# A change to a kernel

A Trainium2 kernel in raw Bass. Each change is traced through the code before it is run; then its result is given, and at the end why.

## The inputs

From the reference program:

~~~python
D_MODEL = 1024
BATCH = 1
SEQ = 256
DEPTH = 2
GRID_W = 64
CTX_LEN = 256
ROPE_BASE = 10000.0
LN_EPS = 1e-5
DEEPNORM_ALPHA = (2 * DEPTH) ** 0.25
DEEPNORM_BETA = (8 * DEPTH) ** -0.25
N_EVEN = (DEPTH + 1) // 2
N_ODD = DEPTH // 2
H_A = 4
DK_A = D_MODEL // 8
DV_A = D_MODEL // 8
CHUNK_A = 128
RET_EXP_FWD = 5.0
RET_EXP_BWD = 5.5
H_B = 4
DK_B = D_MODEL // 16
DV_B = D_MODEL // 8
GLA_RANK = 16
GLA_TAU = 16.0
CHUNK_B = 64
AB_SPLITS = (H_A * DK_A, H_A * DK_A, H_A * DV_A, H_A * DV_A,
             H_B * DK_B, H_B * DK_B, H_B * DV_B, H_B * DV_B, GLA_RANK, GLA_RANK)
AB_IN = sum(AB_SPLITS)
AB_OUT = H_A * DV_A + H_B * DV_B
H_C = 8
DH_C = D_MODEL // 16
DV_C = 2 * DH_C
Q_BLOCK = 128
C_SPLITS = (H_C * 2 * DH_C, H_C * 2 * DH_C, H_C * DV_C)
C_IN = sum(C_SPLITS)
C_OUT = H_C * DV_C
LAMBDA_STD = 0.1
N_GROUPS = 4
EXPERTS_PER_GROUP = 8
N_EXPERTS = N_GROUPS * EXPERTS_PER_GROUP
TOP_K_EXPERT = 2
D_EXPERT = D_MODEL // 2
MOE_BLOCK = 128
N_ODD_2 = DEPTH // 2
def setup_inputs(seed=0):
    out = dict(first_inputs(seed))
    for name, value in second_inputs(seed + 1).items():
        if name != "x":
            out[name + "_2"] = value
    return out
def setup_inputs(seed=0):
    import zlib
    import numpy as np
    out = dict(_drawn_inputs(seed))
    spreads = {}
    factors = {'ada_b': 7.418,
     'ln1_b': 3.44,
     'ln2_b': 3.356,
     'ab_w_lr_f': 7.678,
     'ab_b_lr_f': 24.279,
     'ab_w_lr_b': 6.684,
     'ab_b_lr_b': 8.0,
     'ab_gn_a': 8.0,
     'ab_gn_b': 8.0,
     'c_lq1': 7.359,
     'c_lk1': 6.981,
     'c_lq2': 8.0,
     'c_lk2': 6.637,
     'c_subln_g': 8.0,
     'moe_b_grp': 8.0,
     'moe_b_rexp': 8.0,
     'ctx_2': 4.907,
     'a_q_ln_g_2': 8.0,
     'a_kv_ln_g_2': 8.0,
     'a_w_uq_2': 2.962,
     'a_w_uk_2': 3.304,
     'a_q_norm_g_2': 8.0,
     'a_k_norm_g_2': 8.0,
     'b_conf_dw_b_2': 8.0,
     'b_conf_ln_g_2': 42.873,
     'b_conf_ln_b_2': 119.047,
     'norm2_g_2': 5.653}
    for name, (base, spread) in spreads.items():
        noise = np.random.default_rng([zlib.crc32(name.encode()), seed]).standard_normal(out[name].shape)
        drawn = base * np.exp(spread * noise) if base else spread * noise
        out[name] = jnp.asarray(drawn.astype(out[name].dtype))
    for name, factor in factors.items():
        out[name] = (out[name] * factor).astype(out[name].dtype)
    return out
~~~

## The kernel

This version passes the check below. Parts that the changes do not touch are left out, as marked.

~~~python
from contextlib import ExitStack
import math
import numpy as np
import concourse.bass as bass
from concourse import mybir
from concourse.alu_op_type import AluOpType as ALU
F32 = mybir.dt.float32
BF16 = mybir.dt.bfloat16
I32 = mybir.dt.int32
U32 = mybir.dt.uint32
ACT = mybir.ActivationFunctionType
# ... lines 12 to 17 stand in the diff
R = 6
SLOT = 2048
# ... lines 20 to 25 left out
NE = NG * EPG
# ... lines 27 to 79 left out
class Count:
    def __init__(self, sem):
        self.sem, self.base, self.total = sem, 0, 0
    def up(self, times=1):
        self.total += times
        return self.sem
    def at(self, k):
        return self.base + k
def dims(ap, *free):
# ... lines 89 to 101 stand in the diff
        def count(name):
            c = Count(ctx.enter_context(nc.semaphore(name)))
            self.counts.append(c)
            return c
        self.bank = [ctx.enter_context(nc.psum_tensor(f"bank{i}", [P, 512], F32)) for i in range(8)]
        self.ring = sb("ring", R * SLOT)
        self.xres = sb("xres", 4 * D)
        self.mod = sb("mod", 6 * D)
        self.actT = sb("actT", KT * T)
        self.misc = sb("misc", 5 * P)
        self.scx = sb("scx", KT * P)
        self.cols = sb("cols", 64)
        self.stat = sb("stat", 512)
        self.pw = sb("pw", 64)
        self.arena = sb("arena", ARENA)
        self.ident = self.misc[:, 0:P]
        self.before = self.misc[:, P:2 * P]
        self.ones = self.misc[:, 2 * P:3 * P]
# ... lines 120 to 126 stand in the diff
        self.dve_done = count("dve_done")
        self.pool_done = count("pool_done")
        self.params_in = count("params_in")
        self.dve_chain = count("dve_chain")
        self.act_chain = count("act_chain")
        self.pool_chain = count("pool_chain")
# ... lines 133 to 144 stand in the diff
        return self.nc.Block(no_gpsimd_drain=True)
    def linker(self, eng, chain):
        def link(ins):
            ins.then_inc(chain.up(), 1)
            eng.wait_ge(chain.sem, chain.total)
        return link
    def plan(self, src, k, n):
        self.W.append((src, k, n))
    def plan_linear(self, w, n0, n1, width=512, ks=4):
        kt = w.shape[0] // P
        for c in range(n0, n1, width):
            e = min(c + width, n1)
# ... lines 157 to 191 stand in the diff
        with self.stage() as block:
            @block.tensor
            def _(pe):
                g0 = 0
                for ci, (ns, tiles, ncols) in enumerate(chunks):
                    kts = sum(self.W[self.used + j][1] for j in range(ns))
                    kt = 0
                    for j in range(ns):
                        self.arrived(pe, self.used)
                        sl, kk = self.slot(self.used), self.W[self.used][1]
                        for n, m in enumerate(tiles):
                            bank = groups[g0 + n][2]
                            earlier = [q for q in range(g0) if groups[q][2] == bank]
                            if j == 0 and earlier:
                                pe.wait_ge(*out_of(earlier[-1]))
# ... lines 207 to 213 left out
                        else:
                            mm.then_inc(self.weights_used.up(), 1)
                            self.frees(self.used, self.weights_used)
                        kt += kk
                        self.used += 1
# ... lines 219 to 229 stand in the diff
                    if on_act:
                        act.wait_ge(self.pe_done.sem, self.pe_done.at(g + 1))
                        nc.scalar.activation(dest(ci, m), self.bank[bank][:, 0:chunks[ci][2]],
# ... lines 233 to 248 stand in the diff
        groups = [(t, g, 4 if 4 * g + 4 <= nb else nb - 4 * g) for t in range(nt) for g in range(G)]
        assert len(groups) <= 8
        with self.stage() as block:
# ... lines 252 to 255 left out
            @block.vector
# ... lines 257 to 262 stand in the diff
                    dst, bank = taken(dve, n)
                    nc.vector.tensor_scalar(dst, bank, scale, None, ALU.mult)
            @block.scalar
            def _(act):
                for n in range(0, len(groups), 2):
                    dst, bank = taken(act, n)
                    nc.scalar.activation(dst, bank, ACT.Copy, scale=scale)
# ... lines 270 to 317 left out
    def st_add_norm(self, y, nt, i_gate, g_row, b_row, buf, finish=None):
        nc = self.nc
        with self.stage() as block:
            @block.gpsimd
            def _(pool):
                self.load_params(pool, [(buf[:, 0:D], rows_to_all(g_row, D)), (buf[:, D:2 * D], rows_to_all(b_row, D))])
                self.rstd(pool, nt, self.dve_done.at(1))
# ... lines 325 to 330 stand in the diff
                for t in range(nt):
# ... lines 332 to 340 left out
                dve.wait_ge(self.params_in.sem, self.params_in.at(32))
                for t in range(nt):
                    ins = nc.vector.tensor_tensor(self.x_tile(t), self.x_tile(t), buf[:, 0:D], ALU.mult)
# ... lines 344 to 387 stand in the diff
# ... lines 388 to 395 left out
    def mixer_ab(self):
        nc, I = self.nc, self.I
        O, VA, G, QKB, VB, LRT, QBT, XX = 0, 4096, 6144, 10240, 12288, 14336, 14848, 16896
# ... lines 399 to 403 left out
        def dest(c, t):
# ... lines 405 to 412 stand in the diff
            def _(pool):
                self.load_params(pool, [(A(rope_at, 512).rearrange("p (t n) -> p t n", t=2),
                                         I["k_rope_a"].rearrange("(t p) n -> p t n", p=P))])
            @block.tensor
            def _(pe):
                self.arrived(pe, self.used)
                sl = self.slot(self.used)
# ... lines 420 to 425 left out
                for t in range(4):
                    for q in range(4):
                        mm = nc.tensor.transpose(self.bank[1 + t][:, q * P:(q + 1) * P],
                                                 A(QKB + t * 512 + q * P, P), self.ident)
# ... lines 430 to 436 stand in the diff
                nc.scalar.activation(self.arena[0:32, LRT:LRT + 512], self.bank[0][0:32, :], ACT.Copy)
# ... lines 438 to 441 left out
            def _(dve):
                link = self.linker(dve, self.dve_chain)
                dve.wait_ge(self.params_in.sem, self.params_in.at(16))
# ... lines 445 to 452 left out
            def _(pool):
                self.load_params(pool, [(A(TAB[2 * i], 2048), I["k_ret"][:, 2048 * i:2048 * (i + 1)]) for i in range(2)])
# ... lines 455 to 496 left out
            def _(act):
                for h in range(4):
                    act.wait_ge(self.sem["mix_done"].sem, self.sem["mix_done"].at(h + 1))
                    nc.scalar.activation(dims(A(O + h * P, 1), [D, 4], [1, P]), self.bank[6 + h % 2][:, :],
                                         ACT.Copy).then_inc(self.act_done.up(), 1)
        LA, GT = XX, XX + 2048
        QD, KD, KTT, KTOK = XX + 3200, XX + 4224, XX + 5248, XX + 6272
# ... lines 504 to 514 left out
            def _(pe):
                pe.wait_ge(self.params_in.sem, self.params_in.at(80))
                for t in range(4):
                    nc.tensor.matmul(self.bank[t][:, :], self.arena[0:32, LRT + t * P:LRT + (t + 1) * P],
                                     wlr(slice(0, 32), 0, 512), start=True, stop=True).then_inc(self.pe_done.up(), 1)
# ... lines 520 to 532 left out
            def _(act):
                act.wait_ge(self.dve_done.sem, self.dve_done.at(1))
                nc.scalar.activation(self.actT[:, 0:2048], self.actT[:, 0:2048], ACT.Exp, scale=-1.0).then_inc(self.act_done.up(), 1)
                act.wait_ge(self.act_done.sem, self.act_done.at(1))
                nc.scalar.activation(self.actT[:, 0:2048], self.actT[:, 0:2048], ACT.Ln, bias=1.0).then_inc(self.act_done.up(), 1)
# ... lines 538 to 544 left out
            def _(pool):
                self.load_params(pool, [(A(GN, 512), rows_to_all(I["ab_gn_a"][0], 512)), (A(GN + 512, 512), rows_to_all(I["ab_gn_b"][0], 512))])
                self.rstd(pool, 32, self.dve_done.at(1))
            @block.scalar
            def _(act):
                nc.scalar.activation(A(XX + 1024, 4096), A(G, 4096), ACT.Silu).then_inc(self.act_done.up(), 1)
# ... lines 551 to 575 left out
    def gla_pair(self, pair, at):
        nc, A = self.nc, self.A
        QT, KTb = at["QBT"] + pair * T, at["QBT"] + 2 * T + pair * T
        LA, GT, QD, KD, KTT, KTOK = at["LA"], at["GT"], at["QD"], at["KD"], at["KTT"], at["KTOK"]
        actT = self.actT
# ... lines 581 to 689 left out
    def plan_experts(self, layer):
        for p in range(NE // 2):
            for src, k, n in self.pair_sources(layer, p):
                self.plan(src, k, n)
# ... lines 694 to 707 left out
        nc, I, A, misc = self.nc, self.I, self.A, self.misc
# ... lines 709 to 824 left out
    def experts(self, layer, nt, part):
        nc, A, bank, sm = self.nc, self.A, self.bank, self.sem
        YS, Q, PW, PK, XS, SG, HH, HT, RS, WT = MOE_BUFFERS
        Y = 0
        PAIRS = NE // 2
# ... lines 830 to 846 left out
        with self.stage() as block:
# ... lines 848 to 856 left out
            def _(pe):
                pe.wait_ge(sm["pick_ready"].sem, sm["pick_ready"].at(1))
                gather_pair().then_inc(sm["gather_done"].up(), 1)
            @block.scalar
            def _(act):
                act.wait_ge(sm["gather_done"].sem, sm["gather_done"].at(1))
                take_tokens().then_inc(sm["xs_ready"].up(), 1)
        with self.stage() as block:
# ... lines 865 to 875 left out
# ... lines 876 to 890 stand in the diff
# ... lines 891 to 893 left out
                last = self.pair_sources(layer, PAIRS - 1)
# ... lines 895 to 909 stand in the diff
# ... lines 910 to 981 left out
            def _(pe):
                for n in range(2 * nt):
                    nc.tensor.matmul(bank[n][:, :], A(Q + n // 2 * P, P), A(YS + n % 2 * 512, 512),
                                     start=True, stop=True).then_inc(self.pe_done.up(), 1)
            @block.vector
            def _(dve):
                for n in range(2 * nt):
                    dve.wait_ge(self.pe_done.sem, self.pe_done.at(n + 1))
                    y = A(Y + n * 512, 512)
                    nc.vector.tensor_tensor(y, y, bank[n][:, :], ALU.add)
# ... lines 992 to 1016 left out
        nc, A, bank = self.nc, self.A, self.bank
# ... lines 1018 to 1127 left out
    def st_attention(self, n, ncomp, operands, value, scale, dv, out_at, P0, lam=None):
        nc, A, sm, bank = self.nc, self.A, self.sem, self.bank
# ... lines 1130 to 1230 left out
    def st_unmix(self, buf):
        nc = self.nc
        with self.stage() as block:
            @block.gpsimd
# ... lines 1235 to 1240 stand in the diff
                nc.vector.tensor_copy(self.xres[:, 0:2 * D], buf)
    def mixer_c(self):
        nc, I, A = self.nc, self.I, self.A
        QR, K, V, QT, KTT, O, XX = 0, 2048, 6144, 10240, 12288, 16384, 18432
        self.st_transpose(lambda t: A(t * D, D), 4, self.put_mixed, self.modulated(lambda t: A(t * D, D), 0))
        self.st_unmix(A(0, 2048))
# ... lines 1247 to 1254 stand in the diff
            @block.gpsimd
            def _(pool):
# ... lines 1257 to 1262 stand in the diff
                dve.wait_ge(self.params_in.sem, self.params_in.at(80))
# ... lines 1264 to 1273 left out
                dve.wait_ge(self.act_done.sem, self.act_done.at(1))
                nc.vector.scalar_tensor_tensor(A(LAM, 8), A(LAM, 8), LAM_INIT, A(LAM + 8, 8), ALU.add, ALU.subtract)
            @block.scalar
            def _(act):
                act.wait_ge(self.dve_done.sem, self.dve_done.at(1))
                nc.scalar.activation(A(LAM, 16), A(LAM, 16), ACT.Exp).then_inc(self.act_done.up(), 1)
# ... lines 1280 to 1290 left out
            def _(pool):
                self.load_params(pool, [(A(GN, D), rows_to_all(I["c_subln_g"][0], D))])
                self.rstd(pool, 16, self.dve_done.at(1))
# ... lines 1294 to 1307 left out
    def st_rms_mod(self, src, z, nt, g_row, i_shift, G):
        nc, A = self.nc, self.A
        with self.stage() as block:
            @block.gpsimd
            def _(pool):
                self.load_params(pool, [(A(G, D), rows_to_all(g_row, D))])
                self.rstd(pool, nt, self.dve_done.at(1))
            @block.vector
            def _(dve):
                link = self.linker(dve, self.dve_chain)
# ... lines 1318 to 1323 stand in the diff
                for t in range(nt):
# ... lines 1325 to 1328 left out
    def st_add(self, y, nt, i_gate):
        nc = self.nc
        with self.stage() as block:
# ... lines 1332 to 1337 stand in the diff
                for t in range(nt):
                    nc.vector.tensor_tensor(self.x_tile(t), self.x_tile(t), y(t), ALU.add)
    def st_group_rms(self, rows, G, g_row, width, more=None):
        nc, A = self.nc, self.A
        n = len(rows)
        with self.stage() as block:
            @block.gpsimd
            def _(pool):
                self.load_params(pool, [(A(G, width), rows_to_all(g_row, width))])
                self.rstd(pool, n, self.dve_done.at(1))
            @block.vector
            def _(dve):
                link = self.linker(dve, self.dve_chain)
                self.moments(link, lambda i: [rows[i]], n, RMS_EPS, False).then_inc(self.dve_done.up(), 1)
                dve.wait_ge(self.params_in.sem, self.params_in.at(16))
# ... lines 1353 to 1355 left out
    def mixer_mla(self):
        nc, I, A = self.nc, self.I, self.A
        CQ, KV, UF, CQT, CKT, QM, KM, VM = 0, 768, 1920, 2944, 3712, 4736, 6272, 9344
        QT, KTT, FT, O, XX = 11392, 13440, 17536, 19584, 20608
        Z = 0
        with self.stage() as block:
            @block.gpsimd
            def _(pool):
                self.load_params(pool, [(self.arena[0:64, Z + t * D:Z + (t + 1) * D],
# ... lines 1365 to 1370 stand in the diff
        self.st_linear(lambda m, k: self.actT[:, k * T + m * P:k * T + m * P + P],
# ... lines 1372 to 1377 left out
        self.st_linear(lambda m, k: A(CQT + k * SEQ + m * P, P), [(1, [0, 1], 384)] * 2, lambda c, t: A(QM + 768 * t + 384 * c, 384))
# ... lines 1379 to 1384 stand in the diff
                    nc.vector.tensor_copy(dims(A(KM + 768 * t, 1), [96, 8], [1, 64]), dims(A(XX + 512 * t, 1), [64, 8], [1, 64]))
                    nc.vector.tensor_copy(dims(A(KM + 768 * t + 64, 1), [96, 8], [1, 32]), dims(A(KV + 288 * t + 256, 1), [0, 8], [1, 32]))
# ... lines 1387 to 1391 left out
            def _(pool):
                self.load_params(pool, [(A(XX, 128).rearrange("p (t n) -> p t n", t=2), I["k_rope_m"].rearrange("(t p) n -> p t n", p=P)),
                                        (A(DT, 1024), I["k_dft_tok"]), (A(DC, 256), I["k_dft_ch"])])
# ... lines 1395 to 1435 left out
        I, H = self.I, 256
# ... lines 1437 to 1443 left out
    def ffn(self, l):
        nc, I, A, bank, sm = self.nc, self.I, self.A, self.bank, self.sem
# ... lines 1446 to 1451 left out
        with self.stage() as block:
            @block.tensor
            def _(pe):
# ... lines 1455 to 1482 left out
                for j in range(n):
                    if j + 1 < n:
                        gateup(j + 1)
# ... lines 1486 to 1492 stand in the diff
# ... lines 1493 to 1495 left out
                    nc.scalar.activation(A(SG + 512 * (j % 2), 512), bank[2 * (j % 2)][:, :], ACT.Silu).then_inc(silu_done.up(), 1)
            @block.vector
            def _(dve):
                link = self.linker(dve, self.dve_chain)
                for j in range(n):
# ... lines 1501 to 1503 left out
# ... lines 1504 to 1509 stand in the diff
                nc.vector.tensor_tensor(self.xres[:, 0:2 * D], self.xres[:, 0:2 * D], A(TMP, 2048), ALU.add)
    def mixer_conv(self):
        nc, I, A, bank, actT = self.nc, self.I, self.A, self.bank, self.actT
# ... lines 1513 to 1517 left out
        rows = [("b_conf_dw_2", 31), ("b_sc_dw_2", 3), ("b_conf_dw_b_2", 1), ("b_conf_ln_g_2", 1), ("b_conf_ln_b_2", 1)]
        with self.stage() as block:
            @block.tensor
            def _(pe):
# ... lines 1522 to 1535 left out
                pe.wait_ge(self.params_in.sem, self.params_in.at(80))
                for c in range(4):
                    mm = nc.tensor.transpose(bank[6][:, 64 * c:64 * c + 37], self.arena[0:37, RW + c * P:RW + (c + 1) * P], self.ident[0:37, 0:37])
# ... lines 1539 to 1545 stand in the diff
                for name, k in rows:
                    src = I[name][0] if k > 1 else I[name]
# ... lines 1548 to 1551 left out
            def _(act):
                for j in range(0, 10, 2):
                    act.wait_ge(self.pe_done.sem, self.pe_done.at(j + 1))
                    nc.scalar.activation(A(U + 512 * j, 512), bank[j % 6][:, :], ACT.Sigmoid if j == 2 else ACT.Copy).then_inc(self.act_done.up(), 1)
# ... lines 1556 to 1565 left out
        with self.stage() as block:
# ... lines 1567 to 1611 left out
            def _(act):
                act.wait_ge(self.dve_done.sem, self.dve_done.at(3))
                nc.scalar.activation(A(CV, 1024), A(CV, 1024), ACT.Sqrt).then_inc(self.act_done.up(), 1)
# ... lines 1615 to 1619 left out
# ... lines 1620 to 1636 stand in the diff
        self.plan_linear(I["a_w_uq_2"][0].rearrange("r h d -> r (h d)"), 0, 768, width=384)
        self.plan_linear(I["a_w_uk_2"][0].rearrange("r h d -> r (h d)"), 0, 512)
# ... lines 1639 to 1683 stand in the diff
# ... lines 1684 to 1686 left out
    I = {n: nc.dram_tensor(n, a.shape, mybir.dt.from_np(a.dtype), kind="ExternalInput").ap() for n, a in arrays.items()}
# ... lines 1688 to 1691 left out
~~~

## The check

Each version is built for the chip and then run in the instruction-level simulator with its race detector on. The run must end, and the outputs must be finite and agree with the reference within bounds. A version can fail by a data race, a semaphore race, a deadlock, NaN or inf, wrong values, a read of memory that it has not written, or a refusal by the build. The simulator fills memory that was never written with NaN and refuses most reads of bytes that still belong to an earlier tile.

## Change 1, to the kernel above

~~~diff
--- before.py
+++ after.py
@@ -12,6 +12,10 @@
 AX_X = mybir.AxisListType.X
 P = 128
 D = 1024
+AB_CHUNKS = [[0, 1, 2, 3]] * 7
+AB_ROUNDS = [(0, 1), (0, 2), (1, 0), (1, 1), (1, 2), (2, 0), (2, 1)]
+C_CHUNKS = [[0, 1]] * 2 + [[0, 1, 2, 3]] * 4
+C_ROUNDS = [(2, 2), (3, 0), (3, 1), (3, 2)]
 KT = D // P
 SEQ = 256
 T = 2 * SEQ
@@ -89,13 +93,13 @@
     return bass.AP(tensor=ap.tensor, offset=ap.offset, ap=[list(ap.ap[0])] + [list(f) for f in free])
 def rows_to_all(ap_row, n):
     return bass.AP(tensor=ap_row.tensor, offset=ap_row.offset, ap=[[0, P], [1, n]])
-def build_program(nc, I, out, debug=None):
+def build_program(nc, I, out):
     ctx = ExitStack()
     with ctx:
-        Program(nc, ctx, I, out, debug).run()
+        Program(nc, ctx, I, out).run()
 class Program:
-    def __init__(self, nc, ctx, I, out, debug):
-        self.nc, self.I, self.out, self.debug = nc, I, out, debug
+    def __init__(self, nc, ctx, I, out):
+        self.nc, self.I, self.out = nc, I, out
         def sb(name, n, dt=F32, p=P):
             return ctx.enter_context(nc.sbuf_tensor(name, [p, n], dt))
         self.counts = []
@@ -120,7 +124,6 @@
         self.iota = self.misc[:, 3 * P:4 * P]
         self.mean_of = self.misc[:, 4 * P:5 * P]
         self.loaded = [ctx.enter_context(nc.semaphore(f"loaded{i}")) for i in range(R)]
-        self.freed = {}
         self.weights_used = count("weights_used")
         self.pe_done = count("pe_done")
         self.act_done = count("act_done")
@@ -133,12 +136,17 @@
         self.sem = {n: count(n) for n in (
             "silu_done", "h_ready", "gather_done", "xs_ready", "pick_ready",
             "weigh_ready", "turned", "turn_out", "ys_ready", "sum_done", "added", "exp_done", "max_done",
+            "vec_in", "bias_in", "x_in", "mods_in", "ada_bias", "ada_done", "ada_added", "ada_stored",
             "score_done", "h_turned", "hT_ready", "pieces_used", "gateup_done", "down_done", "mix_done", "aT_ready", "o_out", "o_done", "stored", "ov_loaded")}
         self.ov = [([ctx.enter_context(nc.semaphore(f"ov{l}_weights{j}")) for j in range(6)],
                     *(ctx.enter_context(nc.semaphore(f"ov{l}_{n}")) for n in ("pe", "act", "dve", "slots_free"))) for l in range(2)]
         self.W = []
         self.sent = 0
         self.used = 0
+        self.place = []
+        self.slot_loads = [0] * R
+        self.released = [(s, None, 0) for s in range(R)]
+        self.mods = nc.dram_tensor("mods_scratch", (4 * 2 * 6 * D,), F32).ap()
     def stage(self):
         for c in self.counts:
             c.base = c.total
@@ -157,35 +165,43 @@
             for k in range(0, kt, ks):
                 kk = min(ks, kt - k)
                 self.plan(w[k * P:(k + kk) * P, c:e].rearrange("(k p) n -> p k n", p=P), kk, e - c)
+    def assign(self, upto):
+        while len(self.place) < min(upto, len(self.W)) and self.released:
+            s, sem, value = self.released.pop(0)
+            self.place.append((s, self.slot_loads[s], sem, value))
+            self.slot_loads[s] += 1
     def slot(self, i):
+        self.assign(i + 1)
         _, k, n = self.W[i]
-        s = i % R
+        s = self.place[i][0]
         return self.ring[:, s * SLOT:s * SLOT + k * n].rearrange("p (k n) -> p k n", k=k)
-    def feed(self, sp, upto):
-        while self.sent < min(upto, len(self.W)):
+    def feed(self, sp):
+        self.assign(len(self.W))
+        while self.sent < len(self.place):
             i = self.sent
-            if i >= R:
-                sem, value = self.freed[i - R]
+            s, _, sem, value = self.place[i]
+            if sem is not None:
                 sp.wait_ge(sem, value)
-            sp.dma_start(self.slot(i), self.W[i][0]).then_inc(self.loaded[i % R], 16)
+            sp.dma_start(self.slot(i), self.W[i][0]).then_inc(self.loaded[s], 16)
             self.sent += 1
     def arrived(self, pe, i):
-        pe.wait_ge(self.loaded[i % R], 16 * (i // R + 1))
+        self.assign(i + 1)
+        s, earlier, _, _ = self.place[i]
+        pe.wait_ge(self.loaded[s], 16 * (earlier + 1))
     def frees(self, w, c):
-        self.freed[w] = (c.sem, c.total)
+        self.released.append((self.place[w][0], c.sem, c.total))
     def load_params(self, pool, pairs):
         for dst, src in pairs:
             pool.dma_start(dst, src, allow_slow_non_contiguous=True).then_inc(self.params_in.up(16), 16)
     def A(self, off, n):
         assert off + n <= ARENA, (off, n)
         return self.arena[:, off:off + n]
-    def st_linear(self, lhsT, chunks, dest, add=None, params=None):
+    def st_linear(self, lhsT, chunks, dest):
         nc = self.nc
-        first = self.used
         groups = []
         for ci, (ns, tiles, _) in enumerate(chunks):
             for n, m in enumerate(tiles):
-                groups.append((ci, m, 4 * (ci % 2) + n, add is None and len(groups) % 2 == 0))
+                groups.append((ci, m, 4 * (ci % 2) + n, len(groups) % 2 == 0))
         def out_of(g):
             c = self.act_done if groups[g][3] else self.dve_done
             return c.sem, c.at(sum(x[3] == groups[g][3] for x in groups[:g + 1]))
@@ -219,11 +235,7 @@
                     g0 += len(tiles)
             @block.sync
             def _(sp):
-                self.feed(sp, self.used + R)
-            if params:
-                @block.gpsimd
-                def _(pool):
-                    self.load_params(pool, params)
+                self.feed(sp)
             @block.scalar
             def _(act):
                 for g, (ci, m, bank, on_act) in enumerate(groups):
@@ -233,16 +245,117 @@
                                              ACT.Copy).then_inc(self.act_done.up(), 1)
             @block.vector
             def _(dve):
-                if params:
-                    dve.wait_ge(self.params_in.sem, self.params_in.at(16 * len(params)))
                 for g, (ci, m, bank, on_act) in enumerate(groups):
                     if not on_act:
                         dve.wait_ge(self.pe_done.sem, self.pe_done.at(g + 1))
-                        src = self.bank[bank][:, 0:chunks[ci][2]]
-                        if add is None:
-                            nc.vector.tensor_copy(dest(ci, m), src).then_inc(self.dve_done.up(), 1)
-                        else:
-                            nc.vector.tensor_tensor(dest(ci, m), src, add(ci, m), ALU.add).then_inc(self.dve_done.up(), 1)
+                        nc.vector.tensor_copy(dest(ci, m), self.bank[bank][:, 0:chunks[ci][2]]).then_inc(self.dve_done.up(), 1)
+    def spread(self, n, groups):
+        return [(g + 1) * n // groups - g * n // groups for g in range(groups)]
+    def plan_hosting(self, w, chunks, rounds):
+        share = self.spread(8 * len(rounds), sum(len(tiles) for _, tiles in chunks))
+        units = [(l, r, k) for l, r in rounds for k in range(KT)]
+        g = 0
+        for c, tiles in chunks:
+            self.plan_linear(w, c, c + 512)
+            for _ in tiles:
+                for _ in range(share[g]):
+                    self.plan_ada(*units.pop(0))
+                g += 1
+    def plan_ada(self, l, r, k):
+        w = (self.I["ada_w"], self.I["ada_w_2"])[l // 2][l % 2]
+        self.plan(w[k * P:(k + 1) * P, 2048 * r:2048 * (r + 1)].rearrange("(k p) n -> p k n", p=P), 1, 2048)
+    def st_linear_hosting(self, lhsT, chunks, dest, rounds):
+        nc, sm = self.nc, self.sem
+        groups = [(ci, m) for ci, tiles in enumerate(chunks) for m in tiles]
+        share = self.spread(8 * len(rounds), len(groups))
+        units = [(n, l, r, k) for n, (l, r) in enumerate(rounds) for k in range(KT)]
+        after, at = [], 0
+        for n in share:
+            after.append(units[at:at + n])
+            at += n
+        ada_done, ada_added, ada_bias, ada_stored = (sm[n] for n in ("ada_done", "ada_added", "ada_bias", "ada_stored"))
+        kept = self.scx[:, 512:1024]
+        def out_of(g):
+            c = self.act_done if g % 2 == 0 else self.dve_done
+            return c.sem, c.at(g // 2 + 1)
+        with self.stage() as block:
+            @block.tensor
+            def _(pe):
+                def ada(n, l, r, k):
+                    if k == 0 and n >= 2:
+                        pe.wait_ge(ada_added.sem, ada_added.at(n - 1))
+                    self.arrived(pe, self.used)
+                    sl = self.slot(self.used)
+                    for j in range(4):
+                        mm = nc.tensor.matmul(self.bank[6 + n % 2][32 * j:32 * j + 32, :],
+                                              self.scx[:, 256 * (l // 2) + 32 * k:256 * (l // 2) + 32 * k + 32],
+                                              sl[:, 0, 512 * j:512 * j + 512], start=(k == 0), stop=(k == KT - 1))
+                    c = ada_done if k == KT - 1 else self.weights_used
+                    mm.then_inc(c.up(), 1)
+                    self.frees(self.used, c)
+                    self.used += 1
+                g = 0
+                for tiles in chunks:
+                    a = self.used
+                    self.arrived(pe, a)
+                    self.arrived(pe, a + 1)
+                    halves = [self.slot(a), self.slot(a + 1)]
+                    self.used += 2
+                    for m in tiles:
+                        if g >= 6:
+                            pe.wait_ge(*out_of(g - 6))
+                        for k in range(KT):
+                            mm = nc.tensor.matmul(self.bank[g % 6][:, :], lhsT(m, k), halves[k // 4][:, k % 4, :],
+                                                  start=(k == 0), stop=(k == KT - 1))
+                        mm.then_inc(self.pe_done.up(), 1)
+                        if m == tiles[-1]:
+                            self.frees(a, self.pe_done)
+                            self.frees(a + 1, self.pe_done)
+                        for unit in after[g]:
+                            ada(*unit)
+                        g += 1
+            @block.sync
+            def _(sp):
+                self.feed(sp)
+            @block.gpsimd
+            def _(pool):
+                for n, (l, r) in enumerate(rounds):
+                    b = (self.I["ada_b"], self.I["ada_b_2"])[l // 2][l % 2]
+                    if n:
+                        pool.wait_ge(ada_stored.sem, ada_stored.at(32 * n))
+                    for j in range(4):
+                        pool.dma_start(kept[32 * j:32 * j + 32, :], bass.AP(tensor=b.tensor, offset=b.offset + 2048 * r + 512 * j,
+                                                                          ap=[[0, 32], [1, 512]])).then_inc(ada_bias.up(16), 16)
+                    pool.wait_ge(ada_added.sem, ada_added.at(n + 1))
+                    for v in range(2):
+                        pool.dma_start(bass.AP(tensor=self.mods.tensor, offset=self.mods.offset + (2 * l + v) * 6 * D + 2048 * r,
+                                               ap=[[512, 4], [1, 512]]), kept[16 * v:16 * v + 97:32, :]).then_inc(ada_stored.up(16), 16)
+                pool.wait_ge(ada_stored.sem, ada_stored.total)
+            @block.scalar
+            def _(act):
+                for g in range(0, len(groups), 2):
+                    act.wait_ge(self.pe_done.sem, self.pe_done.at(g + 1))
+                    nc.scalar.activation(dest(*groups[g]), self.bank[g % 6][:, :], ACT.Copy).then_inc(self.act_done.up(), 1)
+            @block.vector
+            def _(dve):
+                for g in range(len(groups)):
+                    if g % 2:
+                        dve.wait_ge(self.pe_done.sem, self.pe_done.at(g + 1))
+                        nc.vector.tensor_copy(dest(*groups[g]), self.bank[g % 6][:, :]).then_inc(self.dve_done.up(), 1)
+                    for n, l, r, k in after[g]:
+                        if k == KT - 1:
+                            dve.wait_ge(ada_bias.sem, ada_bias.at(64 * (n + 1)))
+                            dve.wait_ge(ada_done.sem, ada_done.at(n + 1))
+                            nc.vector.tensor_tensor(kept, self.bank[6 + n % 2][:, :], kept, ALU.add).then_inc(ada_added.up(), 1)
+    def load_mod(self, sp, l, lo, hi, vecs):
+        p = P // len(vecs)
+        for half, v in enumerate(vecs):
+            sp.dma_start(self.mod[p * half:p * half + p, lo * D:hi * D],
+                         bass.AP(tensor=self.mods.tensor, offset=self.mods.offset + (2 * l + v) * 6 * D + lo * D,
+                                 ap=[[0, p], [1, (hi - lo) * D]])).then_inc(self.sem["mods_in"].up(16), 16)
+    def mod_here(self, dve):
+        if self.sem["mods_in"].total:
+            dve.wait_ge(self.sem["mods_in"].sem, self.sem["mods_in"].total)
     def st_transpose(self, src, nt, put, prep=None, nb=KT, bw=P, scale=1.0):
         nc = self.nc
         G = -(-nb // 4)
@@ -257,6 +370,7 @@
             def _(dve):
                 link = self.linker(dve, self.dve_chain)
                 if prep:
+                    self.mod_here(dve)
                     for t in range(nt):
                         prep(link, t).then_inc(self.dve_done.up(), 1)
                 for n in range(1, len(groups), 2):
@@ -325,6 +439,7 @@
             @block.vector
             def _(dve):
                 link = self.linker(dve, self.dve_chain)
+                self.mod_here(dve)
                 for t in range(nt):
                     ins = nc.vector.tensor_tensor(y(t), y(t), self.mod_row(i_gate), ALU.mult)
                 link(ins)
@@ -344,44 +459,61 @@
                 link(ins)
                 for t in range(nt):
                     nc.vector.tensor_tensor(self.x_tile(t), self.x_tile(t), buf[:, D:2 * D], ALU.add)
-    def st_ada(self, n_chunks, cvecs, bias_row, first=0):
-        nc = self.nc
-        with self.stage() as block:
-            @block.vector
-            def _(dve):
-                for half, v in enumerate(cvecs):
-                    ins = nc.vector.tensor_copy(dims(self.scx[:, 64 * half:], [P, KT], [1, 64]),
-                                                dims(self.cols[:, 8 * v:], [1, KT], [0, 64]))
-                ins.then_inc(self.dve_done.up(), 1)
-        lo, n = first * 512, n_chunks * 512
-        self.st_linear(lambda m, k: self.scx[:, k * P:(k + 1) * P], [(2, [0], 512)] * n_chunks,
-                       lambda c, m: self.mod[:, lo + c * 512:lo + (c + 1) * 512],
-                       lambda c, m: self.mod[:, lo + c * 512:lo + (c + 1) * 512],
-                       [(self.mod[:, lo:lo + n], rows_to_all(bias_row[lo:lo + n], n))])
-    def st_setup(self):
+    def st_start(self):
         nc, I = self.nc, self.I
         vecs = [I["c"], I["c_ctx"], I["c_2"], I["c_ctx_2"]]
-        with self.stage() as block:
+        WIDE, RAW = 20480, 21504
+        vec_in, bias_in, x_in = (self.sem[n] for n in ("vec_in", "bias_in", "x_in"))
+        with self.stage() as block:
+            @block.tensor
+            def _(pe):
+                pe.wait_ge(vec_in.sem, vec_in.at(80))
+                nc.tensor.transpose(self.bank[7][:, 0:32], self.arena[0:32, RAW:RAW + P], self.ident[0:32, 0:32]).then_inc(self.pe_done.up(), 1)
+                pe.wait_ge(self.dve_done.sem, self.dve_done.at(1))
+                for k in range(KT):
+                    self.arrived(pe, self.used)
+                    sl = self.slot(self.used)
+                    for n in range(4):
+                        mm = nc.tensor.matmul(self.bank[n][:, :], self.arena[:, WIDE + k * P:WIDE + (k + 1) * P],
+                                              sl[:, 0, 512 * n:512 * n + 512], start=(k == 0), stop=(k == KT - 1))
+                    c = self.pe_done if k == KT - 1 else self.weights_used
+                    mm.then_inc(c.up(), 1)
+                    self.frees(self.used, c)
+                    self.used += 1
             @block.sync
             def _(sp):
-                self.feed(sp, R)
+                self.feed(sp)
             @block.gpsimd
             def _(pool):
                 nc.gpsimd.memset(self.pw[:, :], -0.5)
+            @block.scalar
+            def _(act):
                 for v, src in enumerate(vecs):
-                    flat = bass.AP(tensor=src.tensor, offset=src.offset, ap=[[1, P], [P, KT]])
-                    self.load_params(pool, [(self.cols[:, 8 * v:8 * v + 8], flat)])
-                pool.wait_ge(self.params_in.sem, self.params_in.at(64))
-                self.load_params(pool, [(self.misc[:, :], I["k_misc"])] +
-                    [(self.xres[64 * s:64 * s + 64, :].rearrange("p (t d) -> p t d", t=4),
-                      I[n][0].rearrange("(t p) d -> p t d", p=64)) for s, n in enumerate(("x", "ctx"))])
-                pool.wait_ge(self.params_in.sem, self.params_in.at(112))
-            @block.scalar
-            def _(act):
-                act.wait_ge(self.params_in.sem, self.params_in.at(64))
-                nc.scalar.activation(self.stat[:, 0:32], self.cols[:, 0:32], ACT.Silu).then_inc(self.act_done.up(), 1)
-                act.wait_ge(self.act_done.sem, self.act_done.at(1))
-                nc.scalar.activation(self.cols[:, 0:32], self.stat[:, 0:32], ACT.Copy)
+                    act.dma_start(self.arena[8 * v:8 * v + 8, RAW:RAW + P],
+                                  bass.AP(tensor=src.tensor, offset=src.offset, ap=[[P, KT], [1, P]])).then_inc(vec_in.up(16), 16)
+                act.dma_start(self.misc[:, :], I["k_misc"]).then_inc(vec_in.up(16), 16)
+                act.dma_start(self.mod[:, 0:2048], rows_to_all(I["ada_b"][0][0:2048], 2048)).then_inc(bias_in.up(16), 16)
+                for s, n in enumerate(("x", "ctx")):
+                    act.dma_start(self.xres[64 * s:64 * s + 64, :].rearrange("p (t d) -> p t d", t=4),
+                                  I[n][0].rearrange("(t p) d -> p t d", p=64)).then_inc(x_in.up(16), 16)
+                act.wait_ge(self.pe_done.sem, self.pe_done.at(1))
+                nc.scalar.activation(self.cols[:, 0:32], self.bank[7][:, 0:32], ACT.Silu).then_inc(self.act_done.up(), 1)
+            @block.vector
+            def _(dve):
+                dve.wait_ge(self.act_done.sem, self.act_done.at(1))
+                for v in range(2):
+                    ins = nc.vector.tensor_copy(dims(self.arena[:, WIDE + 64 * v:], [P, KT], [1, 64]),
+                                                dims(self.cols[:, 8 * v:], [1, KT], [0, 64]))
+                ins.then_inc(self.dve_done.up(), 1)
+                for v in range(4):
+                    nc.vector.tensor_copy(dims(self.scx[:, 256 * (v // 2) + 16 * (v % 2):], [32, KT], [1, 16]),
+                                          dims(self.cols[:, 8 * v:], [1, KT], [0, 16]))
+                dve.wait_ge(bias_in.sem, bias_in.at(16))
+                dve.wait_ge(self.pe_done.sem, self.pe_done.at(2))
+                for n in range(4):
+                    nc.vector.tensor_tensor(self.mod[:, 512 * n:512 * n + 512], self.bank[n][:, :],
+                                            self.mod[:, 512 * n:512 * n + 512], ALU.add)
+                dve.wait_ge(x_in.sem, x_in.at(32))
     def rope(self, link, view, n, step, width, quarter, cos, sin, tmp):
         nc, m = self.nc, width // quarter // 2
         t1, t2 = tmp[:, 0:n * width], tmp[:, n * width:2 * n * width]
@@ -405,8 +537,7 @@
             off = [O + t * D, O + t * D + 512, VA + t * 512, G + t * D, QKB + t * 512, VB + t * 512,
                    G + t * D + 512][c]
             return A(off, 512)
-        self.st_linear(lambda m, k: self.actT[:, k * T + m * P:k * T + m * P + P],
-                       [(2, [0, 1, 2, 3], 512)] * 7, dest)
+        self.st_linear_hosting(lambda m, k: self.actT[:, k * T + m * P:k * T + m * P + P], AB_CHUNKS, dest, AB_ROUNDS)
         rope_at = XX + 4096
         with self.stage() as block:
             @block.gpsimd
@@ -430,7 +561,9 @@
                     mm.then_inc(self.pe_done.up(), 1)
             @block.sync
             def _(sp):
-                self.feed(sp, self.used + R)
+                self.load_mod(sp, 0, 2, 6, (0, 1))
+                self.load_mod(sp, 1, 0, 2, (0, 1))
+                self.feed(sp)
             @block.scalar
             def _(act):
                 act.wait_ge(self.pe_done.sem, self.pe_done.at(1))
@@ -876,15 +1009,17 @@
             weigh_ready, b_we = per_turn("weigh_ready", 1)
             turn_out, b_to = per_turn("turn_out", 1)
             added, b_ad = per_turn("added", 2 * nt)
-            slot_of = lambda m: self.ring[:, (start + m) % R * SLOT:((start + m) % R + 1) * SLOT]
+            home = [self.place[start + m][0] for m in range(R)]
+            earlier = [self.place[start + m][1] for m in range(R)]
+            slot_of = lambda m: self.ring[:, home[m % R] * SLOT:(home[m % R] + 1) * SLOT]
             @block.sync
             def _(sp):
                 def load(p, m, sources):
                     src, k, n = sources[m % 12]
                     if m % 2 == 0:
                         sp.wait_ge(pieces_used, p * 6 + (b_pu + (m - R) // 2 + 1))
-                    sp.dma_start(slot_of(m).rearrange("p (k n) -> p k n", k=k), src).then_inc(self.loaded[(start + m) % R], 16)
-                assert self.sent == start + R and R == 6
+                    sp.dma_start(slot_of(m).rearrange("p (k n) -> p k n", k=k), src).then_inc(self.loaded[home[m % R]], 16)
+                assert self.sent == len(self.place) == start + R and R == 6 and not self.released
                 with sp.Fori(0, PAIRS - 1) as p:
                     now, later = self.pair_sources(layer, p), self.pair_sources(layer, p + 1)
                     for m in range(6, 12):
@@ -895,15 +1030,17 @@
                 for m in range(6, 12):
                     src, k, n = last[m]
                     sp.wait_ge(pieces_used, 6 * (PAIRS - 1) + b_pu + (m - R) // 2 + 1)
-                    sp.dma_start(slot_of(m).rearrange("p (k n) -> p k n", k=k), src).then_inc(self.loaded[(start + m) % R], 16)
-                    self.freed[start + 12 * (PAIRS - 1) + m] = (pieces_used, 6 * (PAIRS - 1) + b_pu + m // 2 + 1)
+                    sp.dma_start(slot_of(m).rearrange("p (k n) -> p k n", k=k), src).then_inc(self.loaded[home[m % R]], 16)
+                    self.released.append((home[m % R], pieces_used, 6 * (PAIRS - 1) + b_pu + m // 2 + 1))
                 self.sent = self.used = start + 12 * PAIRS
-                self.feed(sp, self.used + R)
+                self.place += [None] * (12 * PAIRS - R)
+                for m in range(R):
+                    self.slot_loads[home[m]] = earlier[m] + 2 * PAIRS
+                self.feed(sp)
             @block.tensor
             def _(pe):
                 def arrived(p, m):
-                    w = start + m
-                    pe.wait_ge(self.loaded[w % R], p * 32 + 16 * (w // R + 1))
+                    pe.wait_ge(self.loaded[home[m % R]], p * 32 + 16 * (earlier[m % R] + m // R + 1))
                 with pe.Fori(0, PAIRS) as p:
                     pe.wait_ge(xs_ready, p + b_xs)
                     for j in range(4):
@@ -1235,6 +1372,9 @@
             def _(pool):
                 self.load_params(pool, [(buf[64 * (t % 2):64 * (t % 2) + 64, (t // 2) * D:(t // 2 + 1) * D],
                                          self.xres[0:64, t * D:(t + 1) * D]) for t in range(4)])
+            @block.sync
+            def _(sp):
+                self.load_mod(sp, 1, 2, 6, (0,))
             @block.vector
             def _(dve):
                 dve.wait_ge(self.params_in.sem, self.params_in.at(64))
@@ -1247,8 +1387,7 @@
         def dest(c, t):
             base = (QR, K, V)[c // 2]
             return A(base + t * D + 512 * (c % 2), 512)
-        self.st_linear(lambda m, k: self.actT[:, k * T + m * P:k * T + m * P + P],
-                       [(2, [0, 1], 512)] * 2 + [(2, [0, 1, 2, 3], 512)] * 4, dest)
+        self.st_linear_hosting(lambda m, k: self.actT[:, k * T + m * P:k * T + m * P + P], C_CHUNKS, dest, C_ROUNDS)
         LQ = XX + 2048 + 256
         LAM = LQ + 2048
         with self.stage() as block:
@@ -1257,6 +1396,9 @@
                 self.load_params(pool, [(A(XX, 256).rearrange("p (t n) -> p t n", t=2), I["k_rope_c"].rearrange("(t p) n -> p t n", p=P))] +
                                  [(A(LQ + 512 * i, 512), rows_to_all(I[n][0].rearrange("h d -> (h d)"), 512))
                                   for i, n in enumerate(("c_lq1", "c_lk1", "c_lq2", "c_lk2"))])
+            @block.sync
+            def _(sp):
+                self.load_mod(sp, 2, 0, 2, (0, 1))
             @block.vector
             def _(dve):
                 link = self.linker(dve, self.dve_chain)
@@ -1318,6 +1460,7 @@
                 self.moments(link, lambda t: [src(t)[:, 0:512], src(t)[:, 512:D]], nt, RMS_EPS, False).then_inc(self.dve_done.up(), 1)
                 dve.wait_ge(self.params_in.sem, self.params_in.at(16))
                 dve.wait_ge(self.pool_done.sem, self.pool_done.at(1))
+                self.mod_here(dve)
                 for t in range(nt):
                     ins = nc.vector.scalar_tensor_tensor(z(t), src(t), self.stat[:, t:t + 1], A(G, D), ALU.mult, ALU.mult)
                 link(ins)
@@ -1332,6 +1475,7 @@
             @block.vector
             def _(dve):
                 link = self.linker(dve, self.dve_chain)
+                self.mod_here(dve)
                 for t in range(nt):
                     ins = nc.vector.tensor_tensor(y(t), y(t), self.mod_row(i_gate), ALU.mult)
                 link(ins)
@@ -1365,6 +1509,9 @@
                                          self.xres[64 * (t % 2):64 * (t % 2) + 64, (t // 2) * D:(t // 2 + 1) * D]) for t in range(4)] +
                     [(self.arena[64:128, Z:Z + 4 * D].rearrange("p (t d) -> p t d", t=4), I["ctx_2"][0].rearrange("(t p) d -> p t d", p=64))])
                 pool.wait_ge(self.params_in.sem, self.params_in.at(80))
+            @block.sync
+            def _(sp):
+                self.load_mod(sp, 2, 2, 6, (0,))
         z = lambda t: A(Z + t * D, D)
         self.st_rms_mod(z, z, 4, I["norm1_g_2"][0], 0, 4096)
         self.st_transpose(z, 4, self.put_mixed)
@@ -1379,6 +1526,9 @@
         self.st_linear(lambda m, k: A(CKT + k * T + m * P, P), [(1, [0, 1, 2, 3], 512)] * 2,
                        lambda c, t: A(XX + 512 * t, 512) if c == 0 else A(VM + 512 * t, 512))
         with self.stage() as block:
+            @block.sync
+            def _(sp):
+                self.load_mod(sp, 3, 0, 2, (0,))
             @block.vector
             def _(dve):
                 for t in range(4):
@@ -1486,7 +1636,7 @@
                     down(j)
             @block.sync
             def _(sp):
-                self.feed(sp, self.used + R)
+                self.feed(sp)
             @block.scalar
             def _(act):
                 for j in range(n):
@@ -1504,6 +1654,7 @@
                     nc.vector.tensor_tensor(A(H + 512 * (j % 2), 512), A(SG + 512 * (j % 2), 512), bank[2 * (j % 2) + 1][:, :],
                                             ALU.mult).then_inc(h_ready.up(), 1)
                 dve.wait_ge(down_done.sem, down_done.at(n))
+                self.mod_here(dve)
                 for q in range(4):
                     ins = nc.vector.tensor_tensor(A(TMP + 512 * q, 512), bank[4 + q][:, :], self.mod_row(5)[:, (q % 2) * 512:(q % 2) * 512 + 512], ALU.mult)
                 link(ins)
@@ -1539,7 +1690,8 @@
                 mm.then_inc(self.pe_done.up(), 1)
             @block.sync
             def _(sp):
-                self.feed(sp, self.used + R)
+                self.load_mod(sp, 3, 2, 6, (0,))
+                self.feed(sp)
             @block.gpsimd
             def _(pool):
                 at, pairs = 0, []
@@ -1620,17 +1772,15 @@
         self.st_add(lambda t: A(t * D, D), 2, 2)
     def run(self):
         I = self.I
-        for l in range(2):
-            self.plan_linear(I["ada_w"][l], 0, 6 * D)
-            if l == 0:
-                self.plan_linear(I["ab_w_in"][0], 0, 3584)
-                self.plan_linear(I["ab_w_in"][0], 3584, 3616, ks=8)
-                self.plan_linear(I["ab_w_out"][0], 0, D)
-            else:
-                self.plan_linear(I["c_w_qkv"][0], 0, 3 * D)
-                self.plan_linear(I["c_w_out"][0], 0, D)
-            self.plan_experts(l)
-        self.plan_linear(I["ada_w_2"][0], 0, 6 * D)
+        for k in range(KT):
+            self.plan_ada(0, 0, k)
+        self.plan_hosting(I["ab_w_in"][0], [(512 * n, tiles) for n, tiles in enumerate(AB_CHUNKS)], AB_ROUNDS)
+        self.plan_linear(I["ab_w_in"][0], 3584, 3616, ks=8)
+        self.plan_linear(I["ab_w_out"][0], 0, D)
+        self.plan_experts(0)
+        self.plan_hosting(I["c_w_qkv"][0], [(512 * n, tiles) for n, tiles in enumerate(C_CHUNKS)], C_ROUNDS)
+        self.plan_linear(I["c_w_out"][0], 0, D)
+        self.plan_experts(1)
         w = I["a_w_in_2"][0]
         for lo, hi in ((0, 384), (384, 672), (672, 1184)):
             self.plan_linear(w, lo, hi)
@@ -1639,45 +1789,26 @@
         self.plan_linear(I["a_w_uv_2"][0].rearrange("r h d -> r (h d)"), 0, 512)
         self.plan_linear(I["a_w_out_2"][0], 0, D)
         self.plan_ffn(0)
-        self.plan_linear(I["ada_w_2"][1], 0, 6 * D)
         self.plan_linear(I["b_w_in_2"][0], 0, 2560, width=256, ks=8)
         self.plan_linear(I["b_w_out_2"][0], 0, D)
         self.plan_ffn(1)
-        self.st_setup()
-        self.st_ada(12, (0, 1), I["ada_b"][0])
+        self.st_start()
         self.mixer_ab()
-        if self.stop("l0mix", 4): return
         self.moe(0, 4)
-        if self.stop("l0", 4): return
-        self.st_ada(4, (0, 1), I["ada_b"][1])
-        self.st_ada(8, (0, 0), I["ada_b"][1], first=4)
         self.mixer_c()
-        if self.stop("l1mix", 2): return
         self.moe(1, 2)
-        if self.stop("l1", 2): return
-        self.st_ada(4, (2, 3), I["ada_b_2"][0])
-        self.st_ada(8, (2, 2), I["ada_b_2"][0], first=4)
         self.mixer_mla()
-        if self.stop("b2mix", 2): return
         self.ffn(0)
-        self.st_ada(12, (2, 2), I["ada_b_2"][1])
         self.mixer_conv()
-        if self.stop("b2conv", 2): return
         self.ffn(1)
         self.store(2)
         assert self.used == len(self.W)
-    def stop(self, name, nt):
-        if self.debug == name:
-            self.W = self.W[:self.sent]
-            self.store(nt)
-            return True
     def store(self, nt):
         nc = self.nc
         with self.stage() as block:
             @block.sync
             def _(sp):
-                rows = self.out[0] if not self.debug else self.out
-                sp.dma_start(rows.rearrange("(t p) d -> p t d", p=P), self.xres[:, 0:nt * D].rearrange("p (t d) -> p t d", t=nt)).then_inc(self.sem["stored"].up(16), 16)
+                sp.dma_start(self.out[0].rearrange("(t p) d -> p t d", p=P), self.xres[:, 0:nt * D].rearrange("p (t d) -> p t d", t=nt)).then_inc(self.sem["stored"].up(16), 16)
                 sp.wait_ge(self.sem["stored"].sem, self.sem["stored"].at(16))
 def kernel(**inputs):
     import concourse.bacc as bacc
~~~

### Trace

1. The diff, in order.
- Constants: chunk and round lists; AB has 28 tiles and 7 rounds, C has 20 tiles and 4 rounds.
- `debug` and `freed` go. Eight counts, `place`, `slot_loads`, `released` and DRAM `mods` (49152 floats) come.
- `assign/slot/feed/arrived/frees` take ring slots from a release list instead of `i % R`.
- `st_linear` loses `add/params`. `st_linear_hosting` uses banks 0-5 for tiles and 6-7 for ada, with `kept` = `scx[:,512:1024]`.
- `load_mod`/`mod_here` move `mods` to `mod` under `mods_in`.
- `st_start` replaces setup and the first ada.
- `experts` uses `home` and `earlier`.
- Six stages gain `load_mod`, five DVE bodies gain `mod_here`, and `run` replans.

2. Ring, first trips. `released` starts with six slots and no semaphore. In `st_start`, pieces 0-5 take slots 0-5. PE releases slot 0 with weights_used=1 after piece 0, so piece 6 gets slot 0 with `earlier`=1 and PE waits for 32 on `loaded[0]`. SP waits weights_used>=1 first. The wait belongs to the very slot being reloaded, on an increment carried by its last matmul; TensorE matmuls finish in program order, so the earlier ones are done too.

3. Can hosting exhaust slots? PE takes a and a+1 and holds both until the last tile, while each ada unit takes one slot and releases it. At most three are held, leaving three others. `arrived` calls `assign(i+1)` while tracing, so piece i always depends on a release earlier in PE order. SP's in-order waits therefore form no cycle. No two loads of one slot are in flight, so `loaded[s]` is unambiguous.

4. Plan against use. AB: 56 units over 28 tiles is two per tile. `plan_hosting` plans two 4x512 pieces per chunk, then per tile its share; PE uses halves, then the units after each tile. C: 32 units over 20 tiles alternate 1 and 2, using the same `spread`. The sequences agree, and the last tile uses the last units.

5. `st_start` chain. Four vector DMAs and misc give vec_in 80. RAW partition 8v+k holds c_v[kP:kP+P], and the transpose puts column 8v+k in bank 7. Silu waits pe_done 1; DVE waits act_done 1; PE waits dve_done 1. WIDE column kP+64v repeats vector v, so mod partitions 0-63 get c and 64-127 get c_ctx. Only rows 0 and 1 of layer 0 (2048 columns, banks 0-3) are made. The add waits bias_in 16 and pe_done 2. `x_in.at(32)` covers both x loads. Each read has a named writer.

6. The removed pool waits covered the vectors, misc and x. PE now waits for the first two, DVE for x; the closing of each stage carries that to the other engines. `memset` of `pw` stays on GpSimd, and no removed wait was on its completion.

7. Ada operands. `scx` at 256*(l//2)+32k holds 16 copies of each vector; l=0,1 use vectors 0,1 and l=2,3 use 2,3. Four matmuls write partitions 32j..32j+31 of bank 6+n%2. Does `start` for j=1 erase j=0? The Trainium skill's page "PSUM — Partial Sum Buffer" states that the cleared zero region is one bank times the written quadrants, so the four groups are independent. The TensorE page lists start 96 among the legal column positions. Moving width 512 fits one bank.

8. Bank reuse. Round 2 returns to bank 6 and waits `ada_added.at(1)`, the round 0 add; round 6 waits for at(5), round 4. Tile 6 returns to bank 0 and waits `out_of(0)`, act_done 1; tile 27 waits out_of(21), dve_done 11, which is the eleventh odd tile. No engine reads a bank being written.

9. `kept` in round 0: four bias DMAs reach 64, DVE waits 64 and ada_done 1, adds in place with one PSUM input, and ada_added becomes 1. Pool then stores rows 0,32,64,96 and 16,48,80,112. Round 1 bias waits ada_stored 32, both stores complete. Could a mixed count satisfy 64? Bias DMAs of the next round are not issued before that, so 64 means all four. The final `wait_ge(ada_stored.sem, ada_stored.total)` holds the stage until DRAM is written.

10. Does DVE block PE in a cycle? With two units per tile, round 0 ends after tile 3. DVE then waits for ada_done 1, which PE reaches after units needing nothing from that DVE add. Pool needs only earlier adds. The dependencies run backward in program order; this closes.

11. `mods` coverage. AB stores (0,1),(0,2),(1,0..2),(2,0),(2,1); C stores (2,2),(3,0..2). Loads: layer 0 rows 2-5 and layer 1 rows 0-1 after AB; layer 1 rows 2-5 at unmix; layer 2 rows 0-1 after C, rows 2-5 in MLA; layer 3 rows 0-1, then 2-5. Every range is stored before its load. Halves (0,1) serve mixed rows, (0,) serves unmixed ones, matching the old vector pairs.

12. Overwrites of `mod`. Layer 1 rows 0-1 replace layer 0 rows after the first transpose consumed them; layer 3 rows 0-1 replace layer 2 rows after `st_rms_mod`. Readers call `mod_here`, waiting for the full total: 64 after AB. The first transpose sees total 0, right because DVE, not a load, wrote those rows in `st_start`, and the closing of that stage orders them before the transpose.

13. `experts`. At entry place length is start+6, since every release was assigned by the preceding feed; outstanding slots are six distinct ones. Piece m of pair p waits 32p+16(earlier+m//6+1); p=0,m=6 gives earlier+2 loads, and each pair adds two per slot. The tail sets slot_loads to earlier+2*PAIRS and pads `place` by 12*PAIRS-6, exactly to `used`. Six releases with the final pieces_used values are appended before that. The counts close.

14. Hidden: other users of `scx` between `st_start` and the C hosting, and the remaining `frees` calls. The printed lines show no overwrite.

15. Weighing: no fault follows from the printed lines. The riskiest new access is the in-place `kept` with its stores and reload, closed by `pool.wait_ge(ada_stored.sem, ada_stored.at(32 * n))`. A pass is expected; the remaining doubt is the strided-partition store and the unprinted code.

Verdict before the run: it passes the check (chance of passing: 79 in 100).

### Result

The version passed the check. It also gave the right result on a Trainium2 chip.

## Why change 1 passed

A near version deadlocked:

~~~text
DeadlockException: Deadlock detected!
simulate(): machine quiescent with 41 timeline(s) still parked — deadlock:
  core 0 I-129: parked on SemWait { wait: SyncWait { sync_type: semaphore, id: 107, ant_name: Some("pe_done"), wait_mode: sem_ge_imm, wait_value: Some(2), wait_reg: None }, receive_overhead_ns: 7 }
  core 0 I-144: parked on SemWait { wait: SyncWait { sync_type: semaphore, id: 97, ant_name: Some("barrier_Pool_Activation_PE_DVE_SP_release"), wait_mode: sem_ge_imm, wait_value: Some(1), wait_reg: None }, receive_overhead_ns: 4 }
[cut]
~~~

From that version to this one:

~~~diff
--- before.py
+++ after.py
@@ -466,10 +466,4 @@
         vec_in, bias_in, x_in = (self.sem[n] for n in ("vec_in", "bias_in", "x_in"))
         with self.stage() as block:
-            @block.sync
-            def _(sp):
-                self.feed(sp)
-            @block.gpsimd
-            def _(pool):
-                nc.gpsimd.memset(self.pw[:, :], -0.5)
             @block.tensor
             def _(pe):
@@ -487,4 +481,10 @@
                     self.frees(self.used, c)
                     self.used += 1
+            @block.sync
+            def _(sp):
+                self.feed(sp)
+            @block.gpsimd
+            def _(pool):
+                nc.gpsimd.memset(self.pw[:, :], -0.5)
             @block.scalar
             def _(act):
~~~

The most fragile point is which loads SP issues inside `st_start`. Engine bodies are traced in the order they are written. `feed` first calls `self.assign(len(self.W))`, and `assign` places a piece only while `self.released` is non-empty. At the start that list holds six slots. PE consumes eight pieces, `for k in range(KT)`, and adds releases with `self.frees(self.used, c)` while its body is traced.

In the passing version `@block.tensor` precedes `@block.sync`. `feed` therefore sees PE's releases and issues pieces 6 and 7, each behind its `weights_used` wait.

The near version differs only in having the sync and GpSimd bodies before the tensor body, and the GpSimd body is only a `memset` that takes no slot. By the code, `feed` then sends pieces 0-5 and ends. PE's `arrived` places piece 6 in slot 0 and waits for 32 on `loaded[0]`, which holds 16. The next `feed` lies in a later stage. The last matmul never raises `pe_done` to 2. I-129 is parked on exactly that value, likely `dve.wait_ge(self.pe_done.sem, self.pe_done.at(2))`. I-144 is parked on the barrier release. PE's own wait is not in the cut message.

The rule comes from the code: `feed` must be traced after the releases that its loads need. `st_linear_hosting` keeps the same order. In `experts`, the sync body appends its own releases before `self.feed(sp)`.

The trace in hindsight. The forecast was right. Steps 2 and 3 came nearest, following slots and release waits, but neither asked whether `feed` is traced after PE's `frees`. That order decides the near version, so the absence of a deadlock was only partly shown.

Step 3, "piece i always depends on a release earlier in PE order", is false: pieces 0-5 carry `None` from the initial list.

Step 4, "alternate 1 and 2", is false: `spread(32, 20)` gives 1, 2, 1, 2, 2, repeated four times, 32 in all.

Step 13's "every release was assigned by the preceding feed" rests on left-out `frees` calls, and step 14 leaves `scx` open. The simulator pass settles both for that run, along with the strided-partition store; the chip gave the right result too.

To carry over. When a load queue is built from a release list filled while another engine's body is traced, check that the body calling `feed` is written after the body calling `frees` in every stage that consumes more pieces than there are free slots.
